# A change to a kernel

A Trainium2 kernel in Tile. Each change is traced through the code before it is run; then its result is given, and at the end why.

## The inputs

From the reference program:

~~~python
D_MODEL = 1024
BATCH = 1
SEQ = 256
DEPTH = 2
HEAD_DIM = 64
BLOCK = 128
DIFF_HEADS = 6
DIFF_QK_DIM = HEAD_DIM // 2
DIFF_V_DIM = HEAD_DIM
DIFF_WIDTH = DIFF_HEADS * DIFF_V_DIM
GMLP_GROUPS = 4
GMLP_GROUP_DIM = 64
GMLP_WIDTH = GMLP_GROUPS * GMLP_GROUP_DIM
CHUNK = 128
SWA_HEADS = 6
SWA_KV_HEADS = 2
SWA_GROUP = SWA_HEADS // SWA_KV_HEADS
SWA_WIDTH = SWA_HEADS * HEAD_DIM
WINDOW = 128
MIX_WIDTH = DIFF_WIDTH + GMLP_WIDTH + SWA_WIDTH
IN_SIZES = (DIFF_HEADS * 2 * DIFF_QK_DIM, DIFF_HEADS * 2 * DIFF_QK_DIM, DIFF_WIDTH,
            GMLP_WIDTH, GMLP_WIDTH,
            SWA_WIDTH, SWA_KV_HEADS * HEAD_DIM, SWA_KV_HEADS * HEAD_DIM)
IN_WIDTH = 384 + 384 + 384 + 256 + 256 + 384 + 128 + 128
D_FF = ((-(-8 * D_MODEL // 3) + 255) // 256) * 256
PLE_DIM = 256
N_ATTN_HEADS = DIFF_HEADS + SWA_HEADS
ALIBI_MAX_EXP = 8.0
EPS = 1e-6
NEG_INF = -1e30
GRID_W = 64
CTX_LEN = 256
N_MOD = 6
NORM_EPS = 1e-6
LN_EPS = 1e-5
A_WIDTH = 3 * D_MODEL // 4
A_HEAD_DIM = 64
def setup_inputs(seed=0):
    out = dict(first_inputs(seed))
    for name, value in second_inputs(seed + 1).items():
        if name != "x":
            out[name + "_2"] = value
    return out
def setup_inputs(seed=0):
    import zlib
    import numpy as np
    out = dict(_drawn_inputs(seed))
    spreads = {}
    factors = {'lam_q2': 6.922,
     'gmlp_ln_b': 4.791,
     'swa_sinks': 5.246,
     'g_ple_gate': 4.035,
     'ctx_2': 18.218,
     'c_ctx_2': 13.943,
     'l0_mod_b_2': 6.396,
     'l0_norm1_2': 8.0,
     'l0_w2_2': 64.0,
     'l0_a0_2': 8.0,
     'l0_a2_2': 8.0,
     'l0_k_k_2': 64.0,
     'l0_k_a_2': 8.0,
     'l0_lnx_g_2': 64.0,
     'l0_lnx_b_2': 64.0,
     'l0_norm2_2': 64.0,
     'l1_mod_b_2': 35.254,
     'l1_norm1_2': 64.0,
     'l1_q_norm_2': 64.0,
     'l1_k_norm_2': 64.0,
     'l1_dw_b_2': 200.0,
     'l1_cn_g_2': 200.0,
     'l1_cn_b_2': 200.0,
     'l1_norm2_2': 64.0,
     'norm_f_2': 21.856,
     'l0_w0_2': 8.0,
     'l0_pq_2': 5.933,
     'l0_sk1_2': 5.891,
     'l0_sk2_2': 5.916,
     'l0_pu_2': 7.067,
     'l0_pv_2': 5.769,
     'l1_mod_w_2': 3.025,
     'l1_w_in_2': 3.629,
     'l1_dw_w_2': 8.0,
     'l1_w_out_2': 3.601,
     'l1_pq_2': 5.638,
     'l1_sk1_2': 5.602,
     'l1_sk2_2': 5.706,
     'l1_pu_2': 6.71,
     'l1_pv_2': 5.676}
    for name, (base, spread) in spreads.items():
        noise = np.random.default_rng([zlib.crc32(name.encode()), seed]).standard_normal(out[name].shape)
        drawn = base * np.exp(spread * noise) if base else spread * noise
        out[name] = jnp.asarray(drawn.astype(out[name].dtype))
    for name, factor in factors.items():
        out[name] = (out[name] * factor).astype(out[name].dtype)
    return out
~~~

## The kernel

This version passes the check below. Parts that the changes do not touch are left out, as marked.

~~~python
# ... lines 1 to 5 stand in the diff
from concourse import mybir
F = mybir.dt.float32
R = mybir.dt.float32r
BF = mybir.dt.bfloat16
I32 = mybir.dt.int32
U32 = mybir.dt.uint32
AF = mybir.ActivationFunctionType
OP = mybir.AluOpType
# ... lines 14 to 16 left out
D = 1024
T = 256
DFF = 2816
NFF = DFF // 128
EPS = 1e-6
# ... lines 22 to 31 stand in the diff
    return np.ascontiguousarray(w.reshape(k // 128, 128, n // 128, 128).transpose(2, 1, 0, 3))
def pack_tm(w, nc):
    k, n = w.shape
# ... lines 35 to 40 left out
def prep(i):
# ... lines 42 to 44 left out
    for l in range(2):
        w = i["w_in"][l]
        aq, ak, av, bu, bv, cq, ck, cv = np.split(w, np.cumsum([384, 384, 384, 256, 256, 384, 128]), axis=1)
        cq = cq.reshape(D, 2, 3, 64).transpose(0, 2, 1, 3).reshape(D, 384)
# ... lines 49 to 54 left out
        a[f"wffo{l}"] = i["w_ffn_out"][l].reshape(NFF, 128, D)
# ... lines 56 to 70 left out
    for l in range(2):
# ... lines 72 to 76 left out
        sk = np.stack([i[f"l{l}_sk1_2"], i[f"l{l}_sk2_2"]], 1)
# ... lines 78 to 88 left out
        np.stack([cols(g(n)[d]) for n in ("w0", "a0") for d in range(2)], 1))
# ... lines 90 to 105 left out
    sm = np.ones((128, T), np.float32)
# ... lines 107 to 116 left out
    wq = w[:, :768].reshape(D, 12, 64)[:, perm].reshape(D, 768)
    a["w1q"] = pack_tm(wq[:, :512], 512)
    a["w1q2"] = pack_tm(wq[:, 512:], 256)
# ... lines 120 to 126 left out
    a["w1out"] = pack_tm(np.concatenate([wo[:768].reshape(12, 64, D)[perm].reshape(768, D), wo[768:]]), 512)
# ... lines 128 to 136 left out
class K:
    def __init__(self, tc, A):
        self.tc, self.nc, self.A = tc, tc.nc, A
        self.es = ExitStack()
        self.const = self.pool("const", 1)
        self.stream(True)
        self.act = None
        self.turn = {}
        self.wq = tc.nc.sync
        self.pat, self.np = "vg", 0
        self.filler = self.mark = self.vmark = None
        self.nf = {}
        self.nC = 4
        self.sm = self.pool("small", 4)
        self.dram = self.es.enter_context(tc.tile_pool(name="dram", bufs=2, space=DRAM))
        self.ps = self.es.enter_context(tc.tile_pool(name="ps", bufs=1, space=PSUM))
        nc = self.nc
        ii = self.const.tile([128, 128], I32, name="ii")
        nc.gpsimd.iota(ii, pattern=[[1, 128]], base=0, channel_multiplier=-1)
        self.ident = self.const.tile([128, 128], F, name="ident")
        nc.vector.tensor_scalar(self.ident, ii, 0.0, None, op0=OP.is_equal)
        self.mhalf = self.const.tile([128, 1], F, name="mhalf")
        nc.vector.memset(self.mhalf, -0.5)
        self.iota = self.const.tile([128, 128], F, name="iota")
        nc.gpsimd.iota(self.iota, pattern=[[1, 128]], base=0, channel_multiplier=0,
                       allow_small_or_imprecise_dtypes=True)
    def pool(self, name, bufs, stack=None, side=None):
        return (stack or self.es).enter_context(
# ... lines 165 to 171 stand in the diff
            self.stes.close()
    def phase(self, name, side=None):
        k = self
        class P:
            def __enter__(s):
                s.es = ExitStack()
                s.old, k.act = k.act, k.pool(name, 1, s.es, side)
                return k.act
            def __exit__(s, *a):
                k.act = s.old
                s.es.close()
        return P()
    def engines(self, pat):
        self.pat, self.np = pat, 0
    def fill(self, kind):
        n = FILL[kind]
        if isinstance(n, str):
            self.nf[kind] = self.nf.get(kind, -1) + 1
            n = int(n[self.nf[kind] % len(n)])
        if n:
            self.steps(n)
    def side(self, n):
        for _ in range(n):
            next(self.beside, None)
    def steps(self, n):
        if self.filler:
            with self.tc.issue_after(self.mark), self.tc.issue_after(self.vmark):
                for _ in range(n):
                    next(self.filler, None)
    def bank(self, i):
        return self.ps.tile([128, 512], F, name=f"bank{i}", tag=f"bank{i}", bufs=1)
    def cycle(self, kind, a, n):
        i = self.turn[kind] = (self.turn.get(kind, -1) + 1) % n
        return self.bank(a + i)
    def psA(self):
        return self.cycle("A", 0, 2)
    def psT(self):
        return self.cycle("T", 2, 2)
    def psC(self):
        return self.cycle("C", 4, self.nC)
    def less(self, out, a, b, e):
        if e == "g":
# ... lines 214 to 219 stand in the diff
        raw = self.strm.tile([128, 1024], F, name="raw", tag="raw", bufs=self.nraw)
        self.wq.dma_start(raw[:, :n], src)
        hi = self.strm.tile([128, 1024], R, name="whi", tag="whi", bufs=self.nsplit)
        lo = self.strm.tile([128, 1024], R, name="wlo", tag="wlo", bufs=self.nsplit)
        nc.scalar.copy(hi[:, :n], raw[:, :n])
        self.less(lo[:, :n], raw[:, :n], hi[:, :n], self.pat[self.np % len(self.pat)])
        self.np += 1
        if len(shape) == 3:
            return [t[:, :n].rearrange("p (a b) -> p a b", a=shape[1]) for t in (hi, lo)]
        return [hi[:, :n], lo[:, :n]]
    def mms(self, todo):
        for o, l, r, start, stop in todo:
            self.nc.tensor.matmul(o, l, r, start=start, stop=stop, skip_group_check=True)
    def mm_cols(self, out, w, hT, start, stop, nk=8):
# ... lines 234 to 236 left out
    def mm_rows(self, acc, f, w, first, last):
        hs = [slice(h * 512, (h + 1) * 512) for h in range(2)]
        todo = [(acc[t][h], f[i][:, t * 128:(t + 1) * 128], w[0][:, hs[h]], first and i == 0, False)
                for t in range(2) for i in range(2) for h in range(2)]
        todo += [(acc[t][h], f[0][:, t * 128:(t + 1) * 128], w[1][:, hs[h]], False, last)
                 for t in range(2) for h in range(2)]
        self.mms(todo)
    def rsqrt(self, src, n, scale, eps, parts=128, pool=None):
        nc, v = self.nc, self.nc.vector
        pool = pool or self.sm
        t = pool.tile([128, 4, n], F, name=f"rs{n}", tag=f"rs{n}", bufs=2 if n < 64 else 1)
        a, h, y, w = (t[:parts, j] for j in range(4))
        v.tensor_scalar(a, src, float(scale), float(eps), op0=OP.mult, op1=OP.add)
        v.tensor_scalar(w.bitcast(I32), a.bitcast(I32), 1, None, op0=OP.logical_shift_right)
        v.tensor_scalar(y.bitcast(I32), w.bitcast(I32), -1.0, float(0x5F3759DF), op0=OP.mult, op1=OP.add)
        v.tensor_scalar(h, a, -0.5, None, op0=OP.mult)
        for _ in range(3):
            v.tensor_mul(w, y, y)
            v.tensor_mul(w, w, h)
            v.scalar_tensor_tensor(y, w, 1.5, y, op0=OP.add, op1=OP.mult)
        return y
# ... lines 258 to 265 stand in the diff
        nc = self.nc
        ss = self.sm.tile([128, 2], F, name="ss")
        for t in range(2):
            self.sumsq(x[:, t], ss[:, t:t + 1])
        r = self.rsqrt(ss, 2, 1.0 / D, EPS)
        xn = self.act.tile([128, 2, D], F, name="xn", tag="xn", bufs=1)
        for t in range(2):
            nc.vector.tensor_scalar(xn[:, t], x[:, t], r[:, t:t + 1], None, op0=OP.mult)
        self.transT(xn, mul, add, hT=hT)
        return xn
    def transT(self, xn, mul=None, add=None, k0=0, hT=None, nk=8):
        nc = self.nc
        if hT is None:
            hT = [self.act.tile([128, 8, T], R, name="hT" + s, tag="hT" + s, bufs=1) for s in "hl"]
        for k in range(nk):
            if k % 2 == 0:
                ps = self.psT()
            o = ps[:, (k % 2) * T:(k % 2 + 1) * T]
            for t in range(2):
                nc.tensor.transpose(o[:, t * 128:(t + 1) * 128], xn[:, t, k * 128:(k + 1) * 128], self.ident)
            self.split(o, hT, k0 + k, mul[:, k:k + 1] if mul is not None else None,
                       add[:, k:k + 1] if add is not None else None)
        return hT
    def split(self, o, hT, k, mul=None, add=None):
        nc = self.nc
        hi, lo = hT[0][:, k], hT[1][:, k]
        if add is not None:
# ... lines 293 to 302 left out
    def fm(self, hT, w, m, nk=8):
        wp = self.load(w[m].rearrange("p a b -> p (a b)"), [128, nk, 128])
        ps = self.psA()
# ... lines 306 to 308 left out
    def tm(self, hT, w, n, nk=8):
        nch, kp, nc_ = w.shape[1], w.shape[3], w.shape[4]
        if nc_ == 512:
            out = [self.psC() for _ in range(2)]
# ... lines 313 to 315 left out
        for c in range(nch):
            wp = self.load(w[n, c].rearrange("p a b -> p (a b)"), [128, kp, nc_])
# ... lines 318 to 327 left out
    def bcast(self, src, n, name, bufs=1, pool=None, parts=128):
        t = (pool or self.act).tile([128, n], F, name=name, tag=name, bufs=bufs)
        self.nc.gpsimd.dma_start(t, bass.AP(tensor=src.tensor, offset=src.offset, ap=[[0, parts], [1, n]]))
# ... lines 331 to 337 stand in the diff
                self.sumsq(y[t][h], ss[:, h:h + 1])
            nc.vector.tensor_add(ss[:, 2:3], ss[:, 0:1], ss[:, 1:2])
            r = self.rsqrt(ss[:, 2:3], 1, 1.0 / D, EPS)
# ... lines 341 to 348 left out
    def tiles8(self, name):
        return [self.act.tile([128, 8, T], R, name=name + s, tag="hT" + s, bufs=1) for s in "hl"]
    def normed(self, x, mul, add=None):
        hT = self.tiles8("hT")
        with self.phase("nrm"):
            self.normT(x, mul, add, hT)
        return hT
    def first_layer(self, l, x):
        nc, A, v = self.nc, self.A, self.nc.vector
        gcol = self.sm.tile([128, 3, 8], F, name="gcol", bufs=2)
        nc.gpsimd.dma_start(gcol, A[f"gcol{l}"])
        hT = self.normed(x, gcol[:, 0])
        with ExitStack() as es:
            p = self.pool(f"mix{l}", 1, es)
            self.nC = 3
            yT = self.mix1(l, hT, p)
            self.nC = 4
            y = [[None, None], [None, None]]
            for n in range(2):
                o = self.tm(yT, A[f"wout{l}"], n)
                for t in range(2):
                    y[t][n] = o[t]
            self.add_normed(x, y, A[f"grow{l}"][0])
        hT = self.normed(x, gcol[:, 1])
        with ExitStack() as es:
            p = self.pool(f"ffn{l}", 1, es)
            self.engines(PAT[f"ffn{l}"])
            acc = [[self.psC() for _ in range(2)] for _ in range(2)]
            wi = A[f"wffi{l}"]
            def rows(m, f):
                self.mm_rows(acc, f, self.load(A[f"wffo{l}"][m], [128, 1024]), m == 0, m == NFF - 1)
            old = None
            for m in range(NFF):
                ps = self.psA()
                for j in range(2):
                    wp = self.load(wi[2 * m + j].rearrange("p a b -> p (a b)"), [128, 8, 128])
# ... lines 385 to 389 left out
                fs = [p.tile([128, T], R, name="f" + s, bufs=2) for s in "hl"]
                nc.scalar.copy(fs[0], f)
                v.tensor_sub(fs[1], f, fs[0])
                if m:
                    rows(m - 1, old)
                self.fill(f"ffn{l}")
                old = fs
            rows(NFF - 1, old)
            self.engines("vg")
            self.add_normed(x, acc, A[f"grow{l}"][1])
        with ExitStack() as es:
            p = self.pool(f"ple{l}", 1, es)
            pr = p.tile([128, 2, T], F, name="pr")
            nc.gpsimd.dma_start(pr, A[f"pT{l}"])
            pT = [p.tile([128, 2, T], R, name="pT" + s) for s in "hl"]
            nc.scalar.copy(pT[0], pr)
            v.tensor_sub(pT[1], pr, pT[0])
            e = p.tile([128, 2, D], F, name="e")
# ... lines 408 to 413 left out
            for n in range(2):
                o = self.tm(hT, A[f"wpg{l}"], n)
                for t in range(2):
                    sg = p.tile([128, 512], F, name="sg", bufs=2)
                    nc.scalar.activation(sg, o[t], AF.Tanh, scale=0.5)
                    es_ = e[:, t, n * 512:(n + 1) * 512]
                    v.scalar_tensor_tensor(es_, sg, 1.0, es_, op0=OP.add, op1=OP.mult)
                    y[t][n] = es_
            self.add_normed(x, y, A[f"grow{l}"][2])
    def mix1(self, l, hT, p):
        nc, A = self.nc, self.A
        lam_init = 0.8 - 0.6 * math.exp(-0.3 * l)
        dist = self.dist
        lq = p.tile([128, 4, 32], F, name="lq")
        src = A[f"lam{l}"]
        nc.gpsimd.dma_start(lq.rearrange("p a b -> p (a b)"),
                            bass.AP(tensor=src.tensor, offset=src.offset, ap=[[0, 128], [1, 128]]))
# ... lines 431 to 438 left out
        gsub = self.bcast(A[f"gsub{l}"], 64, "gsub", 1, p)
        nc.vector.tensor_scalar(gsub, gsub, 1.0 - lam_init, None, op0=OP.mult)
        lnw = p.tile([128, 2, 256], F, name="lnw")
        src = A[f"lnw{l}"]
        nc.gpsimd.dma_start(lnw.rearrange("p a b -> p (a b)"),
                            bass.AP(tensor=src.tensor, offset=src.offset, ap=[[0, 128], [1, 512]]))
# ... lines 445 to 448 left out
        sink = self.bcast(A[f"sink{l}"], 6, "sink", 1, p)
# ... lines 450 to 458 left out
        for n, dst in ((0, vv), (1, uv)):
            o = self.tm(hT, A[f"win_t{l}"], n)
            for t in range(2):
                nc.scalar.copy(dst[:, t], o[t])
# ... lines 463 to 469 left out
        po = [self.psC() for _ in range(2)]
        for h in range(6):
# ... lines 472 to 480 left out
            mx = self.sm.tile([128, 3, 4], F, name="mx4")
# ... lines 482 to 486 left out
            for t in range(2):
                self.vmark = nc.vector.tensor_scalar(sc[:, 0, t], sc[:, 0, t], mx[:, 2, t:t + 1], None, op0=OP.mult).ins
                nc.vector.tensor_scalar(sc[:, 1, t], sc[:, 1, t], mx[:, 2, 2 + t:3 + t], None, op0=OP.mult)
                self.mark = nc.gpsimd.tensor_add(sc[:, 0, t], sc[:, 0, t], sc[:, 1, t]).ins
            self.fill(f"att{l}")
            self.side(SIDE[l])
            aT = self.prT(sc[:, 0], p)
            for t in range(2):
                for kt in range(2):
                    nc.tensor.matmul(po[t][:, h * 64:(h + 1) * 64], aT[:, kt, t * 128:(t + 1) * 128],
                                     vv[:, kt, h * 64:(h + 1) * 64], start=(kt == 0), stop=(kt == 1))
        for t in range(2):
            ssd = self.sm.tile([128, 6], F, name="ssd")
# ... lines 500 to 502 left out
            r = self.rsqrt(ssd, 6, 1.0 / 64, EPS)
            nc.vector.tensor_mul(o3, po[t][:, :384].rearrange("p (h d) -> p h d", d=64),
                                 r[:, :, None].to_broadcast([128, 6, 64]))
            nc.vector.tensor_mul(o3, o3, gsub[:, None, :].to_broadcast([128, 6, 64]))
        st = self.sm.tile([128, 2, 6], F, name="bst")
        mv = self.sm.tile([128, 2, 2], F, name="bmv")
# ... lines 509 to 511 left out
        r = self.rsqrt(mv[:, :, 1], 2, 1.0, EPS)
# ... lines 513 to 516 left out
        nc.vector.tensor_mul(vn, vn, lnw[:, 0][:, None, :].to_broadcast([128, 2, 256]))
        nc.vector.tensor_add(vn, vn, lnw[:, 1][:, None, :].to_broadcast([128, 2, 256]))
        ps = self.psA()
# ... lines 520 to 528 left out
        for i in range(3):
# ... lines 530 to 539 left out
            mx = self.sm.tile([128, 4, 4], F, name="mx2")
            s4 = sc.rearrange("p g t k -> p (g t) k")
            snk = sink[:, i::3][:, :, None].to_broadcast([128, 2, 2])
# ... lines 543 to 555 left out
                    self.vmark = nc.vector.tensor_scalar(s4[:, j], s4[:, j], mx[:, 3, j:j + 1], None, op0=OP.mult).ins
            for g in range(2):
                h = hs[g]
                j = h % 2
                self.fill(f"win{l}")
                self.side(SIDE[l])
                aT = self.prT(sc[:, g], p)
                for kt in range(2):
                    nc.tensor.matmul(av[h // 2][j * 64:(j + 1) * 64], vv[:, kt, 384 + g * 64:384 + (g + 1) * 64],
                                     aT[:, kt], start=(kt == 0), stop=(kt == 1), tile_position=(0, j * 64))
        for i in range(3):
            self.split(av[i], yT, 5 + i)
        self.engines("vg")
        return yT
    def prT(self, pr, p):
        nc = self.nc
        ps = self.psT()
        for kt in range(2):
            for t in range(2):
                nc.tensor.transpose(ps[:, kt * T + t * 128:kt * T + (t + 1) * 128], pr[:, t, kt * 128:(kt + 1) * 128],
                                    self.ident)
        aT = p.tile([128, 2, T], F, name="aT", bufs=3)
        nc.scalar.copy(aT.rearrange("p a b -> p (a b)"), ps)
        return aT
    def first_block(self, dst, layers=2):
        nc = self.nc
        with ExitStack() as es:
            p = self.pool("dist", 1, es)
            x = p.tile([128, 2, D], F, name="x")
            nc.sync.dma_start(x, self.A["x"].rearrange("(t p) d -> p t d", p=128))
            self.dist = p.tile([128, 2, 2, T], F, name="dist")
            nc.gpsimd.dma_start(self.dist, self.A["dist"])
            for l in range(layers):
# ... lines 589 to 598 stand in the diff
            nc.scalar.copy(out[:, h * 512:(h + 1) * 512], ps)
    def mods0(self):
        nc = self.nc
        self.modc = [self.const.tile([128, 48, 2], F, name=f"modc{l}") for l in range(2)]
        self.cs = self.const.tile([128, 8, 2, 2], R, name="cs")
# ... lines 604 to 611 stand in the diff
            nc.vector.scalar_tensor_tensor(c, th, 1.0, c, op0=OP.add, op1=OP.mult)
            nc.vector.tensor_scalar(c, c, 0.5, None, op0=OP.mult)
            nc.scalar.copy(self.cs[:, :, 0], c)
# ... lines 615 to 641 stand in the diff
        m = self.modc[l].rearrange("p (s k) c -> p s k c", k=8)
        if gate:
            t = self.sm.tile([128, 8], F, name="mgate", bufs=4)
            nc.vector.tensor_copy(t, m[:, 3 * i + 2, :, which])
            return t
        n = self.sm.tile([128, 2, 8], F, name="n12", bufs=2)
        nc.gpsimd.dma_start(n, self.A[f"n12{l}"])
        t = self.sm.tile([128, 2, 8], F, name="mcol", bufs=4)
        nc.vector.scalar_tensor_tensor(t[:, 0], m[:, 3 * i + 1, :, which], 1.0, n[:, i], op0=OP.add, op1=OP.mult)
        nc.vector.tensor_copy(t[:, 1], m[:, 3 * i, :, which])
        return t[:, 0], t[:, 1]
    def peer(self, l, src, dst):
        mul, add = self.modcols(l, 0, 1)
        nc, A, v = self.nc, self.A, self.nc.vector
        NA = 64
        tok = lambda t: t.rearrange("(t p) d -> p t d", p=128)
        with ExitStack() as es:
            p = self.pool("peer", 1, es)
            slots = p.tile([128, 3, T], F, name="slots")
            hT = [Two([p.tile([128, 4, T], R, name="tT" + s, tag="tT" + s, bufs=2) for _ in range(2)]) for s in "hl"]
            gH = [p.tile([128, NA, T], F, name="gH1")]
            with self.phase("peern") as q:
                x = q.tile([128, 2, D], F, name="x")
                nc.sync.dma_start(x, tok(src))
                self.normT(x, mul, add, hT)
            self.engines(PAT["hid"])
            with ExitStack() as es2:
                gen = self.topk(l, hT, slots, self.pool("topk", 1, es2))
                next(gen)
                for e in range(0, NA, 2):
                    ps = self.peer_h(l, hT, e)
                    nc.scalar.activation(gH[0][:, e:e + 2], ps, AF.Gelu)
                    self.fill("hid")
                    for _ in range(4):
                        next(gen, None)
                for _ in gen:
                    pass
            self.engines(PAT["gate"])
            gH.append(self.pool("gH2", 1, es).tile([128, 128 - NA, T], F, name="gH2"))
            for t8 in range(0, T, 8):
                done = NA + t8 // 4
                for t4 in (t8, t8 + 4):
# ... lines 684 to 691 stand in the diff
                        elif j == 2:
                            nc.scalar.activation(o1, self.iota, AF.Abs, bias=slots[:, 0, t:t + 1], scale=-1.0)
                            nc.scalar.activation(o1, o1, AF.Relu, bias=1.0, scale=-1.0)
                        else:
                            v.tensor_scalar(o1, self.iota, slots[:, 0, t:t + 1], None, op0=OP.is_equal)
                        self.vmark = v.tensor_scalar(o2, self.iota, slots[:, 1, t:t + 1], slots[:, 2, t:t + 1],
                                                     op0=OP.is_equal, op1=OP.mult).ins
                        nc.tensor.matmul(ps[:, j * 128:(j + 1) * 128], o2, o1, start=True, stop=True)
# ... lines 700 to 704 left out
                    if done < 128:
                        nc.scalar.copy(gH[1][:, done - NA:, ts], g[:, done:])
                self.fill("gate")
# ... lines 708 to 716 left out
            self.engines(PAT["val"])
            acc = [[self.psC() for _ in range(2)] for _ in range(2)]
# ... lines 719 to 740 left out
        ps = self.psA()
# ... lines 742 to 745 left out
    def scores(self, l, hT, p):
        nc, A = self.nc, self.A
        qT = p.tile([128, 16, T], F, name="qT", tag="big")
        sk = p.tile([128, 16, 128], F, name="sk", tag="mid")
        nc.gpsimd.dma_start(sk, A[f"sk{l}"])
        for m in range(16):
            o = self.fm(hT, A[f"pq{l}"], m)
            nc.scalar.copy(qT[:, m], o)
        S = []
        for t in range(2):
            s = p.tile([128, 16, 128], F, name="s", tag="s", bufs=2)
            for b in range(4):
                ps = self.psT()
                for j in range(4):
                    m = 4 * b + j
                    nc.tensor.matmul(ps[:, j * 128:(j + 1) * 128], qT[:, m, t * 128:(t + 1) * 128], sk[:, m],
                                     start=True, stop=True)
                nc.scalar.copy(s[:, 4 * b:4 * b + 4], ps.rearrange("p (a b) -> p a b", a=4))
            S.append(s)
        return S
    def select(self, s, p, res):
        nc, v = self.nc, self.nc.vector
        iota16 = self.iota[:, :16]
        val = p.tile([128, 16, 16], F, name="val")
# ... lines 770 to 794 left out
        sm = p.tile([128, 2, 8], F, name="smx")
# ... lines 796 to 799 left out
        for c in range(2):
# ... lines 801 to 807 left out
            eq = p.tile([128, 128, 16], F, name="eq", tag="mid")
            v.tensor_tensor(eq, j_f.rearrange("p h s -> p (h s)")[:, :, None].to_broadcast([128, 128, 16]),
                            iota16[:, None, :].to_broadcast([128, 128, 16]), op=OP.is_equal)
            yield
            e4 = eq.rearrange("p (h s) j -> p h s j", h=8)
            v.tensor_tensor(e4, e4, idf[:, :, c][:, :, None, :].to_broadcast([128, 8, 16, 16]), op=OP.mult)
            yield
            v.tensor_reduce(res[c], eq, axis=AX.X, op=OP.add)
            yield
    def topk(self, l, hT, slots, p):
        nc = self.nc
        S = self.scores(l, hT, p)
        yield
        for t in range(2):
            res = [p.tile([128, 128], F, name=f"res{c}") for c in range(3)]
            yield from self.select(S[t], p, res)
            ps = self.psT()
            for c in range(3):
# ... lines 826 to 857 stand in the diff
            yield from self.select(s, q, res)
            v.scalar_tensor_tensor(res[0], res[0], 128.0, res[1], op0=OP.mult, op1=OP.add)
            v.tensor_copy(ix, res[0])
            picks.append((gt, ix))
        yield
        def row(w, ix, s):
            r = p.tile([128, D], F, name="row", tag="row", bufs=3)
# ... lines 865 to 867 left out
        for t in range(2):
            gt, ix = picks[t]
            ts = slice(t * 128, (t + 1) * 128)
            h = p.tile([128, D], F, name="h", tag="ha")
            nc.sync.dma_start(h, self.cg["h"][ts])
            act = p.tile([128, 128], F, name="act")
            rows = []
            for s in range(128 + LAG):
                if s < 128:
                    rows.append(row(A[f"pr{l}"], ix, s))
                if s >= LAG:
                    r = rows.pop(0)
                    v.scalar_tensor_tensor(r, r, 1.0, h, op0=OP.mult, op1=OP.mult,
                                           accum_out=act[:, s - LAG:s - LAG + 1])
                yield
            nc.scalar.activation(act, act, AF.Gelu)
            v.tensor_mul(act, act, gt)
            acc = p.tile([128, D], F, name="acc", tag="ha")
# ... lines 886 to 893 left out
            g = p.tile([128, D], F, name="row", tag="row", bufs=3)
            nc.sync.dma_start(g, self.cg["g"])
            v.tensor_mul(acc, acc, g)
            x = p.tile([128, D], F, name="row", tag="row", bufs=3)
# ... lines 898 to 900 left out
    def state0(self):
        self.s0es = ExitStack()
        sp = self.pool("state", 1, self.s0es)
        self.S = sp.tile([128, 2, 6, 128], F, name="S")
# ... lines 905 to 917 left out
        sh = self.sh = sp.tile([128, 3, 21], F, name="sh")
        self.nc.gpsimd.dma_start(sh[:, 0:2], self.A["shift"])
        self.nc.vector.tensor_add(sh[:, 2], sh[:, 0], sh[:, 1])
        self.nc.vector.tensor_scalar(sh[:, 2], sh[:, 2], -1.0, 1.0, op0=OP.mult, op1=OP.add)
        self.xd = [[self.dram.tile([16, 65, 64], F, name=f"xd{i}{j}", bufs=1) for j in range(2)] for i in range(4)]
        with self.phase("zero") as p:
# ... lines 924 to 929 left out
    def shifted(self, hT, m, z):
        nc, v, sh = self.nc, self.nc.vector, self.sh
        o = self.fm(hT, self.A["w0in"], m)
# ... lines 933 to 939 stand in the diff
            zp = self.pool("z", 1, es)
            yf = zp.tile([128, 2, T], F, name="yf")
            z = [zp.tile([128, 6, T], F, name="zg", tag="zg", bufs=3) for _ in range(3)]
            xx = zp.tile([128, 3, T], F, name="zx")
            with self.phase("m0n", "right") as p:
                hT = [p.tile([128, 8, T], R, name="hT" + s) for s in "hl"]
                x = p.tile([128, 2, D], F, name="x0")
                nc.sync.dma_start(x, src.rearrange("(t p) d -> p t d", p=128))
                self.normT(x, mul, add, hT)
                for m in range(3):
                    self.shifted(hT, 18 + m, xx[:, m])
                nc.scalar.activation(xx[:, 0], xx[:, 0], AF.Tanh)
                nc.scalar.activation(xx[:, 2], xx[:, 2], AF.Tanh, scale=0.5)
                v.tensor_scalar(xx[:, 2], xx[:, 2], 0.5, 0.5, op0=OP.mult, op1=OP.add)
                for f in range(6):
                    for j, m in enumerate((6 + f, f, 12 + f)):
                        self.shifted(hT, m, z[f // 2][:, f % 2 * 3 + j])
                self.fourier(hT, yf, p)
            self.stream(False)
            with ExitStack() as es2:
                wp = self.pool("w", 1, es2)
                old = None
                for g in range(3):
                    st = self.rwkv_group(g, z[g], xx, wp)
                    if g == 1:
                        y = zp.tile([128, 6, T], F, name="y6", tag="zg", bufs=3)
                    if old:
                        self.rwkv_chain(old, last, y, wp)
# ... lines 968 to 975 stand in the diff
                yT = [p.tile([128, 8, T], R, name="yT" + s) for s in "hl"]
                for k in range(8):
                    self.split(y[:, k] if k < 6 else yf[:, k - 6], yT, k)
                self.add_gated(x, yT, A["w0out"], self.modcols(0, which, 0, True), p)
                nc.sync.dma_start(dst.rearrange("(t p) d -> p t d", p=128), x)
    def fourier(self, hT, y, p):
        nc, A = self.nc, self.A
        fT = p.tile([128, 2, T], F, name="zf")
        for m in range(2):
            nc.scalar.copy(fT[:, m], self.fm(hT, A["w0in"], 21 + m))
        cs = p.tile([128, 256], F, name="dftc")
        nc.gpsimd.dma_start(cs, A["dftc"])
# ... lines 988 to 990 left out
        for t in range(2):
            ps = self.psA()
            for f in range(2):
                nc.tensor.matmul(ps[:, f * 256:(f + 1) * 256], fT[:, f, t * 128:(t + 1) * 128], cs, start=True, stop=True)
            nc.scalar.copy(pf[:, t].rearrange("p f c -> p (f c)"), ps)
# ... lines 996 to 1003 left out
    def rwkv_group(self, g, z, xx, p):
# ... lines 1005 to 1011 left out
        for j in range(2):
            src = self.A["lnx"][j]
# ... lines 1014 to 1023 left out
        pr = p.tile([128, 64], F, name="prod")
# ... lines 1025 to 1047 left out
    def rwkv_terms(self, st, i, z, xx, p):
        nc, v, A, cc = self.nc, self.nc.vector, self.A, self.cc
# ... lines 1050 to 1070 left out
        ps = self.bank(3)
# ... lines 1072 to 1076 left out
        ps = self.bank(3)
# ... lines 1078 to 1084 left out
        cs = p.tile([128, 2, 2, T], F, name="cs")
# ... lines 1086 to 1101 left out
        ps = self.bank(3)
# ... lines 1103 to 1110 left out
        ps = self.bank(3)
# ... lines 1112 to 1175 left out
        ps = self.bank(2)
# ... lines 1177 to 1194 left out
    def rwkv_chain(self, st, last, yfm, p):
# ... lines 1196 to 1204 left out
        for step in range(4):
            self.fill("chain")
            for d in range(2):
# ... lines 1208 to 1225 left out
                if not (last and step == 3):
# ... lines 1227 to 1229 left out
                    for i, h in fh:
                        S = self.S[hs[h], d, 2 * g + i, hs[h]]
# ... lines 1232 to 1261 left out
        ps = self.bank(2)
# ... lines 1263 to 1266 left out
    def headnorm(self, q, n, gains, p):
        nc, v = self.nc, self.nc.vector
        ss = p.tile([128, 2 * n], F, name=f"hss{n}")
# ... lines 1270 to 1279 left out
    def mix2(self, src, ctx, dst):
        mx, mc, gate = self.modcols(1, 0, 0), self.modcols(1, 1, 0), self.modcols(1, 0, 0, True)
        nc, A, v = self.nc, self.A, self.nc.vector
        tok = lambda t: t.rearrange("(t p) d -> p t d", p=128)
        with self.phase("mix2") as p:
# ... lines 1285 to 1288 left out
            hT = [p.tile([128, 8, T], R, name="hT" + s) for s in "hl"]
# ... lines 1290 to 1335 left out
            for t in range(2):
                xs = qk[:, t].rearrange("p h (a c d) -> p h a c d", a=2, c=2)
                os_ = qr[:, t].rearrange("p h (a c d) -> p h a c d", a=2, c=2)
                x1, x2, o1, o2 = xs[:, :, :, 0], xs[:, :, :, 1], os_[:, :, :, 0], os_[:, :, :, 1]
# ... lines 1340 to 1396 left out
            cg = self.bcast(A["cn"][0], 256, "cng", 1, p)
# ... lines 1398 to 1401 left out
            pt = self.psT()
# ... lines 1403 to 1418 left out
    def final(self, src, out):
        nc = self.nc
        with self.phase("final") as p:
# ... lines 1422 to 1424 left out
            ss = self.sm.tile([128, 2], F, name="ss")
# ... lines 1426 to 1432 left out
    def add_gated(self, x, yT, w, gate, p):
        nc = self.nc
        gb = p.tile([128, D], F, name="gb")
        self.rowb(gate, gb)
# ... lines 1437 to 1448 left out
def body(tc, A, out):
    k = K(tc, A)
    D_ = lambda n: k.dram.tile([T, D], F, name=n, bufs=1)
    c1, c2, x1, x2, x3, x4, x5 = (D_(n) for n in ("c1", "c2", "x1", "x2", "x3", "x4", "x5"))
    k.mods0()
    gat = ExitStack()
    gp = k.pool("gat", 1, gat)
# ... lines 1456 to 1466 stand in the diff
    ctk.close()
    k.mix0(x1, x2, 0, True)
    k.s0es.close()
    k.peer(0, x2, x3)
    k.steps(1000)
    gat.close()
    k.mix2(x3, c2, x4)
# ... lines 1474 to 1477 left out
def kernel(**inputs):
    import concourse.bacc as _bacc
    from concourse.bass_utils import run_bass_kernel_spmd as _run
    nc = _bacc.Bacc("TRN2", target_bir_lowering=False, num_devices=1)
    arrays, A = {}, {}
    for name, a in prep(inputs).items():
        arrays[f"in_{name}_dram"] = a
        A[name] = nc.dram_tensor(f"in_{name}_dram", a.shape, mybir.dt.from_np(a.dtype), kind="ExternalInput").ap()
    out = nc.dram_tensor("out_0_dram", (T, D), F, kind="ExternalOutput").ap()
# ... lines 1487 to 1489 left out
    return r.results[0]["out_0_dram"].reshape(1, T, D)
~~~

## The check

Each version is built for the chip and then run in the instruction-level simulator with its race detector on. The run must end, and the outputs must be finite and agree with the reference within bounds. A version can fail by a data race, a semaphore race, a deadlock, NaN or inf, wrong values, a read of memory that it has not written, or a refusal by the build. The simulator fills memory that was never written with NaN and refuses most reads of bytes that still belong to an earlier tile. Tile gives a tile its slot at its first write; tiles of one tag take their slots in the order in which the code first writes them, while other ready work may be reordered; a deadlock over slots is found when the kernel is built. The race detector takes semaphore waits and drains, with what follows from them, as order. Queue order serves between TensorE's matmuls and transposes, except in the row-tile case below; on another engine it does not order a compute instruction's write after an earlier compute instruction's read, whatever the distance. It also counts as data races, when nothing orders them, two engines on one PSUM bank and 32-partition quadrant, reads included; two matmuls from different row tiles of one tiling mode into one bank and quadrant; and two Pool instructions in which different Q7 cores both read or both write the same 16 partitions, the cores being counted from each operand's start partition. A wait on an engine's compute instruction covers its earlier compute instructions. Most reads of SBUF or PSUM bytes last written under another tensor's name are refused, padding included.

## Change 1, to the kernel above

~~~diff
--- before.py
+++ after.py
@@ -1,5 +1,6 @@
 import math
 from contextlib import ExitStack
+from itertools import chain
 import numpy as np
 import concourse.bass as bass
 import concourse.tile as tile
@@ -22,10 +23,10 @@
 SLOPES = [2.0 ** (-8.0 * k / 12) for k in range(1, 13)]
 DIFF_SLOPES = SLOPES[6:]
 SWA_SLOPES = SLOPES[:6]
-FILL = dict(att0=4, win0=4, ffn0=4, ple0=0, att1=4, win1=4, ffn1=2, ple1=0, prep=16, chain=8, hid=1, gate=2,
+FILL = dict(att0=0, win0=0, ffn0=4, ple0=0, att1=4, win1=4, ffn1=2, ple1=0, prep=16, chain=8, hid=1, gate=2,
             val="1110")
 LAG = 2
-SIDE = (2, 2)
+SIDE = (6, 6)
 PAT = dict(ffn0="vgv", ffn1="vgv", hid="gv", gate="vvg", val="vvg")
 def pack_fm(w):
     k, n = w.shape
@@ -165,7 +166,7 @@
             self.tc.tile_pool(name=name, bufs=bufs, reuse_waits="tile", **({"side": side} if side else {})))
     def stream(self, on, nsplit=3):
         if on:
-            self.nsplit, self.nraw = nsplit, 4
+            self.nsplit, self.nraw = nsplit, 4 if nsplit == 3 else 3
             self.stes = ExitStack()
             self.strm = self.pool("strm", 1, self.stes, "right")
         else:
@@ -214,6 +215,11 @@
             self.mark = self.nc.gpsimd.tensor_sub(out, a, b).ins
         else:
             self.vmark = self.nc.vector.tensor_sub(out, a, b).ins
+    def raw(self, src, shape):
+        raw = self.strm.tile([128, 1024], F, name="raw", tag="raw", bufs=self.nraw)
+        n = int(np.prod(shape[1:]))
+        self.wq.dma_start(raw[:, :n], src)
+        return raw[:, :n].rearrange("p (a b) -> p a b", a=shape[1])
     def load(self, src, shape):
         nc = self.nc
         n = int(np.prod(shape[1:]))
@@ -258,8 +264,9 @@
     def powh(self, a, n):
         self.nc.gpsimd.tensor_tensor(a, a, self.mhalf.to_broadcast([128, n]), op=OP.pow)
         return a
-    def sumsq(self, src, acc):
-        scr = self.act.tile([128, D], BF, name="sqs", tag="sqs", bufs=1)
+    def sumsq(self, src, acc, scr=None):
+        if scr is None:
+            scr = self.act.tile([128, D], BF, name="sqs", tag="sqs", bufs=1)
         n = src.shape[-1]
         self.nc.scalar.activation(scr[:, :n], src, AF.Square, accum_out=acc)
     def normT(self, x, mul, add=None, hT=None):
@@ -331,7 +338,7 @@
         return t
     def add_normed(self, x, y, grow):
         nc = self.nc
-        g = self.bcast(grow, D, "gbc", 2)
+        g = self.bcast(grow, D, "gbc", 1)
         for t in range(2):
             ss = self.sm.tile([128, 3], F, name="ss3")
             for h in range(2):
@@ -589,10 +596,10 @@
                 with self.phase(f"act{l}"):
                     self.first_layer(l, x)
             nc.sync.dma_start(dst.rearrange("(t p) d -> p t d", p=128), x)
-    def rowb(self, col, out):
+    def rowb(self, col, out, bank=None):
         nc = self.nc
         for h in range(2):
-            ps = self.psT()
+            ps = self.psT() if bank is None else self.bank(bank)
             for k in range(4):
                 nc.tensor.matmul(ps[:, k * 128:(k + 1) * 128], col[:, h * 4 + k:h * 4 + k + 1].to_broadcast([128, 128]),
                                  self.ident, start=True, stop=True)
@@ -604,8 +611,8 @@
         self.modb = self.const.tile([128, 2, 48], F, name="modb")
         for l in range(2):
             nc.gpsimd.dma_start(self.modb[:, l], self.A[f"modb{l}"])
+        c = self.cond = self.const.tile([128, 8, 2], F, name="cond")
         with self.phase("cond") as p:
-            c = p.tile([128, 8, 2], F, name="c")
             nc.gpsimd.dma_start(c, self.A["cT"])
             th = p.tile([128, 8, 2], F, name="th")
             nc.scalar.activation(th, c, AF.Tanh, scale=0.5)
@@ -615,27 +622,31 @@
             nc.vector.tensor_sub(self.cs[:, :, 1], c, self.cs[:, :, 0])
     def mods(self, l, n0, n1, bank=None):
         nc, cs = self.nc, self.cs
+        r = 4 if bank is None else 2
         for n in range(n0, n1):
             ps = self.psA() if bank is None else self.bank(bank)
             for ch in range(4):
-                w = self.load(self.A[f"modw{l}"][n, ch].rearrange("p a b -> p (a b)"), [128, 2, 512])
+                src = self.A[f"modw{l}"][n, ch].rearrange("p a b -> p (a b)")
+                w = self.load(src, [128, 2, 512]) if bank is None else [self.raw(src, [128, 2, 512])]
                 for j in range(2):
                     k = 2 * ch + j
-                    lh = cs[:, k].rearrange("p s c -> p (s c)")
-                    for q in range(2):
-                        nc.tensor.matmul(ps[:4], lh, w[q][:, j], start=(k == 0 and q == 0), stop=(k == 7 and q == 1))
+                    lh = cs[:, k].rearrange("p s c -> p (s c)") if bank is None else self.cond[:, k]
+                    for q in range(len(w)):
+                        nc.tensor.matmul(ps[:r], lh, w[q][:, j], start=(k == 0 and q == 0),
+                                         stop=(k == 7 and q == len(w) - 1))
                 if ch < 3:
                     yield
             row = self.strm.tile([4, 512], F, name="mrow", bufs=1)
-            nc.scalar.copy(row, ps[:4])
+            nc.scalar.copy(row[:r], ps[:r])
             pt = self.psT()
             for k in range(4):
-                nc.tensor.transpose(pt[:, 4 * k:4 * k + 4], row[:, k * 128:(k + 1) * 128], self.ident[:4, :4])
+                nc.tensor.transpose(pt[:, r * k:r * k + r], row[:r, k * 128:(k + 1) * 128], self.ident[:r, :r])
             m = self.modc[l][:, 4 * n:4 * n + 4]
-            p4 = pt[:, :16].rearrange("p (k s c) -> p k s c", s=2, c=2)
+            p4 = pt[:, :4 * r].rearrange("p (k s c) -> p k s c", k=4, c=2)
             bc = self.modb[:, l, 4 * n:4 * n + 4]
             nc.vector.tensor_tensor(m, p4[:, :, 0], bc[:, :, None].to_broadcast([128, 4, 2]), op=OP.add)
-            nc.vector.tensor_add(m, m, p4[:, :, 1])
+            if r == 4:
+                nc.vector.tensor_add(m, m, p4[:, :, 1])
             yield
     def modcols(self, l, which, i, gate=None):
         nc = self.nc
@@ -684,8 +695,8 @@
                     ps = self.psT()
                     for j in range(4):
                         t = t4 + j
-                        o1 = p.tile([128, 128], F, name="o1", bufs=3)
-                        o2 = p.tile([128, 128], F, name="o2", bufs=3)
+                        o1 = p.tile([128, 128], F, name="o1", bufs=6)
+                        o2 = p.tile([128, 128], F, name="o2", bufs=6)
                         if j < 2:
                             self.mark = nc.gpsimd.tensor_scalar(o1, self.iota, slots[:, 0, t:t + 1], None,
                                                                 op0=OP.is_equal).ins
@@ -826,32 +837,56 @@
                 nc.tensor.transpose(ps[:, c * 128:(c + 1) * 128], res[c], self.ident)
             nc.scalar.copy(slots[:, :, t * 128:(t + 1) * 128], ps[:, :384].rearrange("p (c t) -> p c t", c=3))
             yield
-    def ctx_scores(self, l, src):
+    def ctx_front(self, l, src, p, q, bank):
+        nc, v, A = self.nc, self.nc.vector, self.A
+        dram = lambda n, sh: self.dram.tile(sh, F, name=n, bufs=1)
+        S = [q.tile([128, 16, 128], F, name=f"s{t}") for t in range(2)]
+        self.cg = dict(src=src, h=dram("cH", [T, D]), g=dram("cG", [128, D]), S=S)
+        yield from self.mods(0, 6, 12, bank)
         mul, add = self.modcols(l, 1, 1)
-        gate = self.modcols(l, 1, 1, True)
-        nc, v = self.nc, self.nc.vector
-        dram = lambda n, sh: self.dram.tile(sh, F, name=n, bufs=1)
-        self.cg = dict(src=src, S=dram("cS", [2, 128, 2048]), h=dram("cH", [T, D]), g=dram("cG", [128, D]))
-        with self.phase("cs") as p:
-            hT = [p.tile([128, 8, T], R, name="hT" + s) for s in "hl"]
-            x = p.tile([128, 2, D], F, name="x")
-            nc.sync.dma_start(x, src.rearrange("(t p) d -> p t d", p=128))
-            xn = self.normT(x, mul, add, hT)
-            rows = p.tile([128, 3, D], F, name="rows")
-            for j, c in enumerate((mul, add, gate)):
-                self.rowb(c, rows[:, j])
-            for j, op in enumerate((OP.mult, OP.add)):
-                v.tensor_tensor(xn, xn, rows[:, j][:, None, :].to_broadcast([128, 2, D]), op=op)
-            nc.sync.dma_start(self.cg["h"].rearrange("(t p) d -> p t d", p=128), xn)
-            nc.sync.dma_start(self.cg["g"], rows[:, 2])
-            for t, s in enumerate(self.scores(l, hT, p)):
-                nc.sync.dma_start(self.cg["S"][t], s.rearrange("p a b -> p (a b)"))
+        x = [p.tile([128, D], F, name="row", tag="row", bufs=3) for _ in range(2)]
+        ss = self.sm.tile([128, 2], F, name="ss")
+        for t in range(2):
+            nc.sync.dma_start(x[t], src[t * 128:(t + 1) * 128])
+            self.sumsq(x[t], ss[:, t:t + 1], p.tile([128, D], F, name="h", tag="ha"))
+        r = self.rsqrt(ss, 2, 1.0 / D, EPS)
+        for t in range(2):
+            v.tensor_scalar(x[t], x[t], r[:, t:t + 1], None, op0=OP.mult)
+        yield
+        hT = q.tile([128, 8, T], F, name="hT", tag="mid")
+        for k in range(8):
+            ps = self.bank(bank)
+            for t in range(2):
+                nc.tensor.transpose(ps[:, t * 128:(t + 1) * 128], x[t][:, k * 128:(k + 1) * 128], self.ident)
+            v.tensor_scalar(hT[:, k], ps[:, :T], mul[:, k:k + 1], add[:, k:k + 1], op0=OP.mult, op1=OP.add)
+            for t in range(2):
+                nc.tensor.transpose(ps[:, 256 + t * 128:384 + t * 128], hT[:, k, t * 128:(t + 1) * 128], self.ident)
+                nc.scalar.copy(x[t][:, k * 128:(k + 1) * 128], ps[:, 256 + t * 128:384 + t * 128])
+            yield
+        for t in range(2):
+            nc.sync.dma_start(self.cg["h"][t * 128:(t + 1) * 128], x[t])
+        g = p.tile([128, D], F, name="row", tag="row", bufs=3)
+        self.rowb(self.modcols(l, 1, 1, True), g, bank)
+        nc.sync.dma_start(self.cg["g"], g)
+        for m in range(16):
+            w = self.raw(A[f"pq{l}"][m].rearrange("p a b -> p (a b)"), [128, 8, 128])
+            sk = q.tile([128, 128], F, name="sk", bufs=2)
+            nc.sync.dma_start(sk, A[f"sk{l}"][:, m])
+            ps = self.bank(bank)
+            for k in range(8):
+                nc.tensor.matmul(ps[:, :T], w[:, k], hT[:, k], start=(k == 0), stop=(k == 7))
+            qm = q.tile([128, T], F, name="qm", bufs=2)
+            nc.scalar.copy(qm, ps[:, :T])
+            for t in range(2):
+                nc.tensor.matmul(ps[:, 256 + t * 128:384 + t * 128], qm[:, t * 128:(t + 1) * 128], sk, start=True, stop=True)
+            for t in range(2):
+                nc.scalar.copy(S[t][:, m], ps[:, 256 + t * 128:384 + t * 128])
+            yield
     def ctx_experts(self, l, dst, p, q):
         nc, v, A = self.nc, self.nc.vector, self.A
         picks = []
         for t in range(2):
-            s = q.tile([128, 16, 128], F, name="s")
-            nc.sync.dma_start(s.rearrange("p a b -> p (a b)"), self.cg["S"][t])
+            s = self.cg["S"][t]
             gt = p.tile([128, 128], F, name=f"cgt{t}")
             ix = p.tile([128, 128], I32, name=f"cix{t}")
             res = [q.tile([128, 128], F, name=f"res{c}") for c in range(2)] + [gt]
@@ -933,7 +968,7 @@
         nc.scalar.activation(z, o, AF.Copy, scale=sh[:, 2, m:m + 1])
         v.scalar_tensor_tensor(z[:, 1:], o[:, :T - 1], sh[:, 0, m:m + 1], z[:, 1:], op0=OP.mult, op1=OP.add)
         v.scalar_tensor_tensor(z[:, :T - 1], o[:, 1:], sh[:, 1, m:m + 1], z[:, :T - 1], op0=OP.mult, op1=OP.add)
-    def mix0(self, src, dst, which, last, after=()):
+    def mix0(self, src, dst, which, last):
         mul, add = self.modcols(0, which, 0)
         nc, A, v = self.nc, self.A, self.nc.vector
         with ExitStack() as es:
@@ -968,8 +1003,6 @@
                     old = st
                 self.rwkv_chain(old, last, y, wp)
             self.stream(True, 2 if last else 3)
-            for _ in after:
-                pass
             with self.phase("m0o") as p:
                 x = p.tile([128, 2, D], F, name="x1")
                 nc.sync.dma_start(x, src.rearrange("(t p) d -> p t d", p=128))
@@ -1456,11 +1489,11 @@
     k.state0()
     for _ in k.mods(0, 0, 6):
         pass
-    k.mix0(A["ctx"], c1, 1, False, k.mods(0, 6, 12))
-    k.ctx_scores(0, c1)
+    k.mix0(A["ctx"], c1, 1, False)
     ctk = ExitStack()
-    k.filler = k.ctx_experts(0, c2, gp, k.pool("ctk", 1, ctk, "right"))
-    k.beside = k.mods(1, 0, 12, 7)
+    q = k.pool("ctk", 1, ctk, "right")
+    k.beside = chain(k.ctx_front(0, c1, gp, q, 7), k.mods(1, 0, 12, 7))
+    k.filler = k.ctx_experts(0, c2, gp, q)
     k.first_block(x1)
     for _ in k.beside:
         pass
~~~

### Trace

**Step 1. The hunks in order.**
- Import of `chain`.
- `FILL` has att0 and win0 set to 0. `SIDE` goes from (2, 2) to (6, 6).
- `stream`: `nraw` is 4, or 3 when nsplit is 2.
- New `raw`: a "raw" tile in fp32, DMA on `self.wq`, no hi/lo split.
- `sumsq` takes an optional scratch. "gbc" goes to one buffer.
- `rowb` takes an optional bank. The conditioning tile moves to `const` as `self.cond`.
- `mods` with a bank: fp32 weights, 2 rows instead of 4.
- `peer`: o1 and o2 go from 3 to 6 buffers.
- `ctx_scores` becomes the generator `ctx_front` on bank 7, with the scores kept in SBUF tiles of `q`.
- `mix0` loses `after`. `body` chains `ctx_front` and `mods(1, 0, 12, 7)` into `beside`.

**Step 2. `stream` and `raw`.** `nsplit, 4 if nsplit == 3 else 3` parses as a pair whose second member is the conditional. `raw` returns `raw[:, :n].rearrange("p (a b) -> p a b", a=shape[1])`. For `[128, 2, 512]` and `[128, 8, 128]`, n is 1024, the full tile, so both views are sound.

**Step 3. `mods` with r = 2.** `self.cond[:, k]` is [128, 2] fp32 and `w[0][:, j]` is [128, 512] fp32, so output `ps[:2]` fills one bank. The start flag comes at k = 0 and the stop at k = 7. `row[:2]` is written before it is transposed through `ident[:2, :2]`. `pt[:, :8]` splits as k=4, s=1, c=2, and `p4[:, :, 0]` is the whole sum. With r = 4, s is 2 and the second add remains. `cond` holds the finished value after `tensor_scalar(c, c, 0.5, ...)`. Values agree.

**Step 4. Is `modc` ready where it is read?** The first `mix0` uses `modcols(0, which, 0)` and its gate, sections 0 to 2, written by `mods(0, 0, 6)`. `ctx_front` runs `mods(0, 6, 12)`, columns 24 to 47, before `modcols(l, 1, 1)` reads sections 3 and 4 and the gate reads 5. `peer(0, ...)` comes later still. This closes.

**Step 5. `ctx_front` tiles.** The "row" tag has 3 slots: x[0], x[1], g. Scratch "ha" is written twice in sequence and never held. For each k, transposes of x go to `ps[:, :256]`, VectorE writes `hT[:, k]`, then transposes of that go to columns 256 to 511 and ScalarE copies back into x. The second pair of transposes depends on the VectorE output, and Tile serializes same-bank pairs of engines. In the m loop the accumulation in `ps[:, :T]` is finished and copied to `qm` before the score matmuls start, so their bit clearing loses no partial sum. The Trainium skill's PSUM page says `first_mm` clears bits, not data. `hT` (8 KiB) and `eq` share tag "mid", with `hT` last read at m = 15, before `ctx_experts` writes `eq`. Each `bank(7)` tile here is written and drained between two yields.

**Step 6. Is `self.cg` set before `ctx_experts` reads it?** The filler first advances at `fill("ffn0")`, since att0 and win0 are 0. `cg` and S must exist by then, so the number of `beside` steps in layer 0 matters. Per `mods` output column block the yields are three (`if ch < 3`) plus one, so 4. `ctx_front` yields 6 × 4 = 24, then 1 (25), then 8 (33), then 16 (49). Layer 0 makes `self.side(SIDE[l])` calls once per head (6 × 6 = 36) and once per (i, g) pair (3 × 2 × 6 = 36), 72 in total. 49 ≤ 72, so S is complete. That suspicion ends well.

**Step 7. Where does step 72 leave `mods(1, 0, 12, 7)`?** Steps 50 to 72 are 23 yields of it. Blocks n = 0 to 4 take 20. The 21st yield follows ch = 0 of n = 5, the 22nd ch = 1, the 23rd ch = 2. So at the end of layer 0's `mix1`, the `ps = self.bank(bank)` of n = 5 has had matmuls for k = 0 to 5. Its ch = 3 matmuls (k = 6, 7) and `nc.scalar.copy(row[:r], ps[:r])` are not yet traced. They come with step 73, in layer 1's first head. Before the change layer 0 took 12 × 2 = 24 steps, six whole blocks, so the bank was closed at this point.

**Step 8. Does anything need bank 7 between step 72 and step 73?** `first_layer` sets `self.nC = 4` right after `mix1`, and `psC` is `cycle("C", 4, self.nC)`. The two `self.tm(yT, A["wout0"], n)` calls take `out = [self.psC() for _ in range(2)]` each, four consecutive values modulo 4, so banks 4, 5, 6 and 7 are each taken once whatever `turn["C"]` was. Tag "bank7" has `bufs=1`. The wout tile on bank 7 therefore needs the slot that `mods`' n = 5 tile holds, and that tile is released only after all its accessors, the ch = 3 matmuls and the copy included.

**Step 9. Can the ch = 3 work be moved ahead?** Its weight is a "raw" tile in the same tag, with `nraw` = 4, as every `load`. Tiles of one tag are first written in code order, so its DMA must follow the raws of wout0, of all 22 ffn0 rounds (three loads each) and of ple0. Those raws free only as ScalarE and VectorE write "whi" and "wlo", which have 3 slots each and are freed by the matmuls. The wout matmuls into bank 7 wait for the slot, and the ffn0 matmuls wait through `add_normed` for the wout results. With 3 split slots and 4 raw slots, the ch = 3 raw cannot be reached. The cycle is: wout tile on bank 7 waits for the n = 5 release; that waits for the ch = 3 matmul; that waits for its raw slot; that waits for ffn0 weights to be consumed; that waits for x; that waits for wout on bank 7. No reordering breaks it.

**Step 10. Remaining places.** `beside` needs 49 + 48 = 97 of 144 steps, so layer 1 would end it. At `peer`, o1 and o2 grow by 3 KiB while raw shrinks by 4 KiB under nsplit 2. `ctk` grows by about 11 KiB against 4 KiB from "gbc"; the total cannot be formed from the printed lines. `rowb` with bank 7 is drained within one step. `cg["h"]` is read by the experts after its DMA, through a tracked DRAM tile.

**Step 11. Weighing.** The fault of steps 7 to 9 is certain on every schedule: an accumulation tile on bank 7 stays open across the end of layer 0's `mix1`, where bank 7 returns to the `psC` cycle. An SBUF shortage is only possible. The forecast is a deadlock over slots, found at the build.

Verdict before the run: it deadlocks (chance of passing: 5 in 100).

### Result

The version deadlocked.

~~~text
DeadlockException: Deadlock detected!
Tile gbc_7915 (needed by I-7916, InstDMACopy from kernel.py::337) is waiting for a slot of tag 'gbc' (without tag= or offset=, a tile's tag is its name) of pool 'act0' (bufs=1); all of that tag's slots are held by gbc_5633.
Tile bank7_5559 (needed by I-5567, InstMatmult from kernel.py::238) is waiting for a slot of tag 'bank7' (without tag= or offset=, a tile's tag is its name) of pool 'ps' (bufs=1); all of that tag's slots are held by bank7_5457.
Tile whi_5617 (needed by I-5619, InstTensorCopy from kernel.py::230) is waiting for a slot of tag 'whi' (without tag= or offset=, a tile's tag is its name) of pool 'strm' (bufs=3); all of that tag's slots are held by whi_5563, whi_5581, whi_5599.
Tile raw_5875 (needed by I-5876, InstDMACopy from kernel.py::227) is waiting for a slot of tag 'raw' (without tag= or offset=, a tile's tag is its name) of pool 'strm' (bufs=4); all of that tag's slots are held by raw_5615, raw_5760, raw_5790, raw_5845.
If the tiles on a line above must be live at the same time, raise bufs= for their tag or give some of them another tag.
  line 1520, in kernel: with tile.TileContext(nc) as tc:
~~~

## Trying a fix

Steps 7 to 9 found it: `bank7_5457` is the open tile of `mods(1, 0, 12, 7)` and `bank7_5559` the `wout0` output; the `whi` and `raw` lines are the blocked weight stream. A repair can make layer 0's 72 steps end on a block: 49 front yields become 48.

~~~diff
--- before.py
+++ after.py
@@ -853,5 +853,4 @@
         for t in range(2):
             v.tensor_scalar(x[t], x[t], r[:, t:t + 1], None, op0=OP.mult)
-        yield
         hT = q.tile([128, 8, T], F, name="hT", tag="mid")
         for k in range(8):
~~~

The front now yields 24 + 8 + 16 = 48 times, so 24 of layer 0's 72 steps remain: six whole blocks of four, the last one copied out of bank 7. The other 24 steps end inside layer 1's attention heads, also before `nC` returns to 4. The merged step holds no bank across a yield. The main risk is the SBUF total with the larger `ctk` pool, which the printed lines cannot settle. Chance of passing: 81 in 100.

The patched version passed the check.

The pass confirms that closing bank 7 before `self.nC = 4` ends the deadlock, and that the larger `ctk` pool fits; the patched version was not run on a chip. The patch cures the fault. It adds no wait and gives up one step boundary, so normalising x and the first k share a step. The 48 and 24 are not enforced: another `SIDE` value or another yield could reopen it. The pass tests all hunks together.

## Why change 1 failed

The rule that decides is that a tile of tag "bank7", with `bufs=1`, keeps its slot until its last accessor, and that tiles of one tag are first written in code order. The check's statement gives the second half and the message shows the slots held. Before the change layer 0 took 24 steps, six whole blocks, so the bank was closed when `self.nC = 4` returned it to `psC`.

On a chip. The build stops while the instructions are being ordered, so no program exists and nothing reaches a chip.

The trace in hindsight. The forecast was right, and steps 7 to 9 decided it. The message adds the `gbc` wait, a consequence of the same stall that the trace did not foresee. Recounted, 49, 72, 23, 24 and 97 of 144 hold for the failing version, as does the 11 KiB growth of `ctk`. With the patch 49 becomes 48 and 97 becomes 96. One detail of step 9 is false: "wlo" is not written by VectorE alone, since `less` sends the subtractions marked "g" in "vg" and "vgv" to GpSimd; the cycle is the same. The last sentence of step 5 holds only for the `bank(7)` tiles that `ctx_front` takes itself: each tile of its `yield from self.mods(0, 6, 12, bank)` is held across three yields, and those end at step 24, inside layer 0's `mix1`. The doubt over space in step 10 is settled by the run, since the patched version keeps every tile size of the change and builds. That `wout0` is packed in 512 columns is not printed, though `y[t][n]` with n in `range(2)` supports it.

To carry over. When background steps that hold a PSUM bank across yields are recounted or chained, count where the last step in each phase falls, and check that the bank is closed before foreground code takes the same tag, or that the closing work needs nothing that waits for the foreground tile. Here it did, because the closing step's loads share a slot tag with that code.
